# Transformer block with mixed attention heads and a product-key expert layer

A Trainium2 kernel in raw Bass, and a series of changes to it. Each change is traced through the code, then its result is given.

The kernel runs one transformer block over 512 tokens in four tiles of 128: modulated norm, attention with three kinds of heads, a second norm, and an expert layer chosen by product keys. For the first tile the GpSimd queue gathers the chosen expert rows, one choice per token at a time, into a ring of six places; for the other three tiles all 128 chunks of experts go through the tensor engine, with fp32 operands split into high and low parts and the gates applied as weights. The sync queue loads the chunks, the scalar engine makes high parts, exponentials and GELUs, and the vector engine does products, sums and norms. Eight PSUM banks carry `full` and `free` semaphores, and counted semaphores order every other hand-over between engines and DMAs. The final norm of the first tile is done inside the last chunk turns and that of the other three after them, and the sync queue stores each tile when `s_res` counts it.

## The inputs

The reference program's inputs, by name, type and shape:

~~~text
x: float32 [1, 512, 1024]
c: float32 [1, 1024]
norm1_g: float32 [1, 1024]
norm2_g: float32 [1, 1024]
w_ada: float32 [1, 1024, 6144]
b_ada: float32 [1, 6144]
w_in: float32 [1, 1024, 2560]
w_out: float32 [1, 1024, 1024]
lam_q1: float32 [1, 32]
lam_k1: float32 [1, 32]
lam_q2: float32 [1, 32]
lam_k2: float32 [1, 32]
subln_g: float32 [1, 64]
sinks: float32 [1, 6]
peer_wq: float32 [1, 1024, 2048]
peer_keys: float32 [1, 8, 2, 128, 128]
peer_u: float32 [1, 16384, 1024]
peer_v: float32 [1, 16384, 1024]
final_g: float32 [1024]
~~~

## The kernel

This version passes the check below. Parts that the changes do not touch are left out, as marked.

~~~python
import numpy as np
import concourse.bass as bass
from concourse import mybir
from contextlib import ExitStack
P = 128
D, S = 1024, 512
KD = D // P
NT = S // P
HD = 64
NA, NB, NCH = 4, 6, 6
CG = NCH // 2
NHEADS = NA + NB + NCH
QK_TILES, V_COLS = 14, 768
IN_TILES = QK_TILES + V_COLS // P
PH, TOPK, NKEYS = 8, 16, 128
NCHUNK = NKEYS
GT = 1
DT = S - GT * P
GB = 32
RING = 6
AHEAD = 8
SPILL = 40
EARLY = SPILL + AHEAD
MAIN = NCHUNK - SPILL
EPS = 1e-6
LAM_INIT = 0.8 - 0.6
MASKED = -1e30
SLOPES = [2.0 ** (-8.0 * n / NHEADS) for n in range(1, NHEADS + 1)]
HEAD_ORDER = "ABCBACBCABCBACBC"
# ... lines 30 to 41 left out
def peer_block_kernel(nc, x, c_col, norm1_col, w_ada, b_ada, w_in, w_out, lam_vecs, subln_row, sinks_row,
                      norm2_row, wq, keys_t, peer_u, peer_v, u_t, final_row, out):
    f32, u32, f32r = mybir.dt.float32, mybir.dt.uint32, mybir.dt.float32r
    ALU, ACT, AX = mybir.AluOpType, mybir.ActivationFunctionType, mybir.AxisListType.X
    ctx = ExitStack()
    with ctx:
        def sb(name, shape, dt=f32):
            return ctx.enter_context(nc.sbuf_tensor(name, shape, dt))
        def sem(name):
            return ctx.enter_context(nc.semaphore(name))
        base = -(-nc.sbuf_base // 32) * 32
        slab = sb("slab", [P, 184 * 256])
        def at(name, kib, shape, dt=f32):
            return nc.alloc_sbuf_tensor_at(name, shape, dt, offset=base + int(kib * 1024))
# ... lines 56 to 111 left out
        MAPS = NA + NHEADS
# ... lines 113 to 142 left out
        w_outs = ring_w
        onehot = ring_w[:, 0:2, :].rearrange("p a b -> p (a b)")
        sc = qkT[:, 0:8, :]
        qT = qkT[:, 8:11, :]
        bank = {n: ctx.enter_context(nc.psum_tensor("bank_" + n, [P, 512], f32))
                for n in ("S0", "S1", "S2", "T0", "T1", "O0", "O1", "G")}
        full = {n: sem("full_" + n) for n in bank}
        free = {n: sem("free_" + n) for n in bank}
        turn = {}
        fillings = dict.fromkeys(bank, 0)
        s_x, s_out = sem("x_loaded"), sem("out_stored")
        s_c, s_n1, s_lam, s_small = sem("c_loaded"), sem("norm1_loaded"), sem("lam_loaded"), sem("rows_loaded")
        s_ada = [sem("ada_loaded0"), sem("ada_loaded1")]
        s_win = [sem(f"w_loaded{j}") for j in range(8)]
        s_wout, s_keys, s_fin = sem("w_out_loaded"), sem("keys_loaded"), sem("final_loaded")
        s_wq = [sem(f"wq_loaded{j}") for j in range(6)]
        s_const = sem("constants_made")
        s_accd, s_modu, s_rows = sem("mod_summed"), sem("mod_used"), sem("mod_rows_ready")
        s_dv = sem("vector_steps")
        s_ce, s_ss, s_ms, s_std, s_xn = sem("exp_c"), sem("squares"), sem("mean_squares"), sem("std"), sem("xn_ready")
        s_rden = sem("denominators_inverted")
        s_lp, s_le = sem("lam_sums"), sem("lam_exps")
        s_nm, s_exp, s_es, s_comb = sem("nmax_ready"), sem("exp_done"), sem("sink_exp"), sem("probs_ready")
        s_pv = sem("pv_done")
        s_sso, s_so, s_o = sem("o_squares"), sem("o_std"), sem("o_ready")
        s_x1, s_h2 = sem("x1_ready"), sem("h2_ready")
        s_qTu, s_scu = sem("qT_used"), sem("scores_used")
        s_gd, s_ge, s_idx = sem("gate_shifted"), sem("gate_exp"), sem("experts_ready")
        s_got = [sem(f"row_got{j}") for j in range(2 * RING)]
        s_stg, s_clear = sem("staged"), sem("slots_cleared")
        s_dot, s_dgelu, s_wgt, s_acc = sem("row_dots"), sem("row_gelus"), sem("row_weights"), sem("row_sums")
        s_hhi, s_hlo = sem("h_hi_ready"), sem("h_lo_ready")
        s_u, s_v = [sem("u_loaded0"), sem("u_loaded1")], [sem("v_loaded0"), sem("v_loaded1")]
        s_uhi, s_ulo, s_vhi, s_vlo = sem("u_hi_ready"), sem("u_lo_ready"), sem("v_hi_ready"), sem("v_lo_ready")
        s_a, s_gelu, s_pw, s_whi, s_w = sem("a_done"), sem("gelu_done"), sem("w_product"), sem("w_hi"), sem("w_ready")
        s_yv = sem("v_product_done")
        s_g = [sem("gates_loaded0"), sem("gates_loaded1")]
        s_hot, s_gm, s_gt = sem("hot_rows_ready"), sem("gates_made"), sem("gates_taken")
        s_as, s_al = [sem("gelus_stored0"), sem("gelus_stored1")], [sem("gelus_loaded0"), sem("gelus_loaded1")]
        s_gst = [sem("gates_stored0"), sem("gates_stored1")]
        s_x2, s_f2, s_fm, s_fs, s_res = (sem(n) for n in ("x2_ready", "x2_squares", "x2_mean", "x2_std", "result_ready"))
        gates = nc.dram_tensor("gates", [DT // GB, P, NCHUNK, GB], f32).ap()
        spill = nc.dram_tensor("spill", [SPILL, P, DT], f32).ap()
        y_bank = [[bank["S0"], bank["S1"]], [bank["S2"], bank["T0"]], [bank["T1"], bank["G"]]]
        def after(eng, s, n):
            if isinstance(n, int) and n < 1:
                return
            eng.wait_ge(s, n)
        def within(i, last=NCHUNK - 1):
            return not isinstance(i, int) or i <= last
        def chunk_loop(eng, body, turns=((0, 1), (1, 9), (9, 10), (10, 11), (11, 12), (12, 15), (15, 16))):
            for first, end in turns:
                late = first * AHEAD >= MAIN
                if end - first == 1:
                    for c in range(AHEAD):
                        body(first * AHEAD + c, c, late, rows_of(first, c))
                else:
                    with eng.Fori(first, end) as t:
                        for c in range(AHEAD):
                            body(t * AHEAD + c, c, late, [] if late else rows_of(t, c))
        def place_of(n, g):
            return n % RING if isinstance(n, int) else g % RING
        def rows_of(t, c):
            first = (NCHUNK - EARLY) // AHEAD
            if not isinstance(t, int) or t < first:
                return [(12 * t + g, g) for g in range(12 * c // AHEAD, 12 * (c + 1) // AHEAD)]
            if t < first + 2:
                return [(12 * first + 4 * (t - first) + g, g) for g in range(4 * c // AHEAD, 4 * (c + 1) // AHEAD)]
            return []
        def chunk_of(m, late):
            if isinstance(m, int):
                late = m >= MAIN
            return m - MAIN if late else m + SPILL
        def over(i, c, n):
            return i // n if isinstance(i, int) else (i - c) // n + c // n
        BEFORE = [[(0, 1), (1, 4), (4, 5)], [(6, 7)], [(8, 10), (10, 11)]]
        def chunks_before(eng, turns, body):
            for first, end in turns:
                if end - first == 1:
                    for c in range(4):
                        body(4 * first + c, c)
                else:
                    with eng.Fori(first, end) as t:
                        for c in range(4):
                            body(t * 4 + c, c)
        def gate_blocks(eng, tile, body):
            if tile == 0:
                for b in range(4):
                    body(b, b % 2, 20 + b, 4 + b)
            else:
                with eng.Fori(2 * tile, 2 * tile + 2) as two:
                    for b in range(2):
                        body(2 * two + b, b, 2 * two + (12 + 12 * tile + b), 2 * two + (4 - 4 * tile + b))
        tally = {}
        def done(eng, ins, s):
            tally[s.name] = tally.get(s.name, 0) + 1
            ins.then_inc(s, 1)
            eng.wait_ge(s, tally[s.name])
        plan = head_plan()
        JOBS = [(i, j) for i in range(NT) for j in range(NHEADS)]
# ... lines 243 to 245 left out
        ADA_ORDER = [1, 0, 2, 4, 3, 5]
        ADA_HALVES = [(s, b) for s in ADA_ORDER for b in range(2)]
        N = len(JOBS)
        def key_tiles(i, j):
            return range(max(0, i - 1), i + 1) if plan[j][0] == "C" else range(i + 1)
        block = ctx.enter_context(nc.Block())
        @block.tensor
        def _(pe):
            def take(b, key):
                if fillings[b]:
                    pe.wait_ge(free[b], fillings[b])
                fillings[b] += 1
                turn[key] = (b, fillings[b])
                return bank[b]
            def emptied(key):
                b, n = turn[key]
                pe.wait_ge(free[b], n)
# ... lines 263 to 281 left out
            def mod_row(n):
                ps = take("G", ("row", n))
                pe.wait_ge(s_accd, n + 1)
                pe.matmul(ps[:, :], ones[:, :], mod_acc[:, n % 2, :], start=True, stop=False)
                pe.matmul(ps[:, :], ones[0:1, :], b_half[0:1, n % 2, :], start=False, stop=True)\
                    .then_inc(full["G"], 1)
# ... lines 288 to 434 left out
            for tile in range(NT - GT):
# ... lines 436 to 441 left out
                def block_gates(tb, parity, i, slot):
                    for b in range(GB // 4):
                        B = tb * (GB // 4) + b
# ... lines 445 to 467 left out
            def both(m, c, late, _):
                v_chunk(m, c)
                if not late and not (isinstance(m, int) and m + EARLY >= NCHUNK):
                    a_chunk(m + EARLY, c)
            chunk_loop(pe, both, ((0, 1), (1, 10), (10, 11), (11, 15), (15, 16)))
        def taken(eng, key):
            b, n = turn[key]
            eng.wait_ge(full[b], n)
            return bank[b]
        def emptied(eng, key):
            b, n = turn[key]
            eng.wait_ge(free[b], n)
        def half_used(eng, n):
            if n < 3:
                eng.wait_ge(s_modu, n + 1)
            else:
                taken(eng, "mod_cols" if n == 3 else ("row", n))
        def freeing(key):
            return free[turn[key][0]]
        def pv_done(eng, J):
            i, j = JOBS[J]
            if j % 8 == 7:
                taken(eng, ("o", i, j // 8))
            else:
                eng.wait_ge(s_pv, J + 1 - (J + 1) // 8)
        def map_bufs_free(eng, m):
            if m >= 8:
                J = max(a for a in range(N) if first_map[a] <= m - 8)
                taken(eng, ("pT", J))
        @block.sync
        def _(sp):
# ... lines 499 to 508 left out
            def win(e):
                if e >= 8:
                    b, n = turn[("qk", e - 8)]
                    sp.wait_ge(full[b], n)
                sp.dma_start(ring_w[:, e % 8, :], w_in[e]).then_inc(s_win[e % 8], 16)
            sp.dma_start(x_sb[:, :, :], x[0].rearrange("(t p) d -> p t d", p=P)).then_inc(s_x, 16)
            for n in range(4):
                ada(n)
# ... lines 517 to 535 left out
            def load_u(i, c):
                if within(i):
                    after(sp, s_ulo, i - 1)
                    sp.dma_start(u_raw[:, c % 2, :], u_t[bass.ds(i, 1)].rearrange("o p d -> p (o d)"))\
                      .then_inc(s_u[c % 2], 16)
            def load_v(m, c, late):
                if within(m):
                    after(sp, s_vlo, m - 1)
                    sp.dma_start(v_raw[:, c % 2, :], peer_v[bass.ds(chunk_of(m, late) * P, P), :])\
                      .then_inc(s_v[c % 2], 16)
            def load_g(q, parity, late):
                if within(q, NCHUNK // 4 - 1):
                    after(sp, s_pw, 4 * (q - 1))
                    sp.dma_start(g_in[:, parity, :, :, :].rearrange("p b i t -> p b (i t)"),
                                 gates[:, :, bass.ds(chunk_of(4 * q, late), 4), :].rearrange("b p i t -> p b (i t)"))\
                      .then_inc(s_g[parity], 16)
                    if late or (isinstance(q, int) and 4 * q >= MAIN):
                        sp.dma_start(a_act[:, 4 * parity:4 * parity + 4, :],
                                     spill[bass.ds(q * 4 - MAIN, 4)].rearrange("i p t -> p i t"))\
                          .then_inc(s_al[parity], 16)
            for e in (13, 14, 15):
                b, n = turn[("q", e)]
                sp.wait_ge(full[b], n)
            load_u(0, 0)
            load_u(1, 1)
            with sp.Fori(1, EARLY // 2 + 1) as two:
                load_u(2 * two, 0)
                load_u(2 * two + 1, 1)
            for parity in range(2):
                sp.wait_ge(s_gst[parity], 16 * (DT // GB // 2))
            sp.wait_ge(s_idx, NT)
            for q in range(2):
                load_g(q, q, False)
                load_v(q, q, False)
            def loads(m, c, late, _):
                if isinstance(m, int) and m == MAIN:
                    sp.wait_ge(s_ulo, NCHUNK)
                    sp.dma_start(fin_row[:, :], final_row.partition_broadcast(P)).then_inc(s_fin, 16)
                load_v(m + 2, c, late)
                if not late:
                    load_u(m + EARLY + 2, c)
                if c % 4 == 3:
                    load_g(over(m, c, 4) + 2, c // 4, late)
            chunk_loop(sp, loads)
            for i in range(NT):
                sp.wait_ge(s_res, i + 1)
                sp.dma_start(out[0, i * P:i * P + P, :], x_sb[:, i, :]).then_inc(s_out, 16)
            sp.wait_ge(s_out, 16 * NT)
        @block.gpsimd
        def _(pool):
            pool.memset(ident[:, :], 0.0).then_inc(s_const, 1)
            pool.memset(ones[:, :], 1.0).then_inc(s_const, 1)
            pool.iota(ndist[:, :], [[1, S]], base=-(S - P), channel_multiplier=-1,
                      allow_small_or_imprecise_dtypes=True).then_inc(s_const, 1)
            pool.iota(iota16[:, :], [[1, TOPK]], base=0, channel_multiplier=0,
                      allow_small_or_imprecise_dtypes=True).then_inc(s_const, 1)
            pool.iota(iota_k[:, :], [[1, NKEYS]], base=0, channel_multiplier=0,
                      allow_small_or_imprecise_dtypes=True).then_inc(s_const, 1)
            pool.wait_ge(s_const, 5)
            pool.affine_select(out=ident[:, :], in_=ident[:, :], compare_op=ALU.not_equal, fill=1.0, base=0,
                               pattern=[[-1, P]], channel_multiplier=1).then_inc(s_const, 1)
            pool.affine_select(out=ndist[:, :], in_=ndist[:, :], compare_op=ALU.is_ge, fill=MASKED, base=S - P,
                               pattern=[[-1, S]], channel_multiplier=1).then_inc(s_const, 1)
            pool.wait_ge(s_const, 7)
            pool.affine_select(out=ndist_w[:, :], in_=ndist[:, 2 * P:4 * P], compare_op=ALU.is_ge, fill=MASKED,
                               base=-1, pattern=[[1, 2 * P]], channel_multiplier=-1).then_inc(s_const, 1)
            for k in range(KD):
                emptied(pool, ("h2T", k))
                pool.wait_ge(s_hhi, k + 1)
                pool.tensor_tensor(h_lo[:, k, :], hT[:, k, GT * P:S], h_hi[:, k, :].bitcast(f32), ALU.subtract)\
                    .then_inc(s_hlo, 1)
            def split_u(i, c):
                if not within(i):
                    return
                pool.wait_ge(s_uhi, i + 1)
                pool.tensor_tensor(u_lo[:, c % 2, :], u_raw[:, c % 2, :], u_hi[:, c % 2, :].bitcast(f32),
                                   ALU.subtract).then_inc(s_ulo, 1)
            split_u(0, 0)
            for tile in range(NT - GT):
                chunks_before(pool, BEFORE[tile], lambda i, c: split_u(i + 1, c + 1))
                gate_blocks(pool, tile, lambda tb, parity, i, slot: split_u(i + 1, parity + 1))
            def gather(n, c):
                if not within(n):
                    return
                place = place_of(n, c)
                if not isinstance(n, int) or n >= RING:
                    pool.wait_ge(s_dot, n + 1 - RING)
                    pool.sem_inc(s_clear, 1)
                    pool.wait_ge(s_acc, n + 1 - RING)
                    pool.sem_inc(s_clear, 1)
                pool.tensor_copy(stage[:, place:place + 1], eidx[:, bass.ds(n, 1)]).then_inc(s_stg, 1)
                pool.wait_ge(s_stg, n + 1)
                pool.sem_inc(s_clear, 1)
                for table, slot in ((peer_u, 2 * place), (peer_v, 2 * place + 1)):
                    pool.indirect_dma_start(rows[slot][:, :], None, table[:, :],
                                            bass.IndirectOffsetOnAxis(stage[:, place:place + 1], 0))\
                        .then_inc(s_got[slot], 16)
            pool.wait_ge(s_idx, NT)
            for parity in range(2):
                pool.wait_ge(s_gst[parity], 16 * (DT // GB // 2))
            for n in range(RING - 2):
                gather(n, n)
            def split_and_gather(m, c, late, numbers):
                for n, g in numbers:
                    gather(n + RING - 2, g + RING - 2)
                if not late:
                    split_u(m + EARLY + 1, c + 1)
            chunk_loop(pool, split_and_gather)
        @block.scalar
        def _(act):
            act.dma_start(c_in[:, :], c_col).then_inc(s_c, 16)
            act.dma_start(n1_col[:, :], norm1_col).then_inc(s_n1, 16)
            act.dma_start(lam_in[:, :, :].rearrange("p a b -> p (a b)"), lam_vecs.partition_broadcast(P))\
               .then_inc(s_lam, 16)
            act.dma_start(subln[:, :], subln_row.partition_broadcast(P)).then_inc(s_small, 16)
            act.dma_start(sinks[:, :], sinks_row.partition_broadcast(P)).then_inc(s_small, 16)
            act.dma_start(a2_row[:, :], norm2_row.partition_broadcast(P)).then_inc(s_small, 16)
            act.wait_ge(s_c, 16)
            act.activation(c_tmp[:, :], c_in[:, :], ACT.Exp, scale=-1.0).then_inc(s_ce, 1)
            act.wait_ge(s_lp, 1)
            act.activation(lam_s[:, 2:4], lam_s[:, 0:2], ACT.Exp).then_inc(s_le, 1)
            act.wait_ge(s_x, 16)
            for i in range(NT):
                act.activation(xn[:, i, :], x_sb[:, i, :], ACT.Square, accum_out=ss[:, i:i + 1]).then_inc(s_ss, 1)
            act.wait_ge(s_ms, 1)
            act.activation(rstd[:, 0:NT], ss[:, 0:NT], ACT.Sqrt).then_inc(s_std, 1)
            emptied(act, "mod_cols")
            for k in range(KD):
# ... lines 664 to 669 left out
            def exps(J):
# ... lines 671 to 673 left out
                for m in range(first_map[J], first_map[J] + len(maps)):
                    act.wait_ge(s_nm, m + 1)
                    act.activation(Sb[:, m % 8, 0:n], Sb[:, m % 8, 0:n], ACT.Exp, scale=scale,
                                   bias=nmax[:, m:m + 1], accum_out=den[:, m:m + 1]).then_inc(s_exp, 1)
                if kind == "C":
                    a = i * NCH + c
                    act.activation(esink[:, a:a + 1], sinks[:, c:c + 1], ACT.Exp,
                                   bias=nmax[:, m:m + 1]).then_inc(s_es, 1)
            def take_pT(J):
                n = len(key_tiles(*JOBS[J])) * P
                ps = taken(act, ("pT", J))
                if J >= 2:
                    pv_done(act, J - 2)
                act.activation(pT[:, J % 2, 0:n], ps[:, 0:n], ACT.Copy).then_inc(freeing(("pT", J)), 1)
            act.wait_ge(s_accd, 12)
            for J in range(N + 7):
# ... lines 690 to 693 left out
                if J >= 3 and (J - 3) % NHEADS == NHEADS - 1:
                    i = (J - 3) // NHEADS
                    act.wait_ge(s_sso, i + 1)
                    act.activation(sso[:, i, :, 1], sso[:, i, :, 0], ACT.Sqrt).then_inc(s_so, 1)
                if J >= 7 and (J - 7) % NHEADS == NHEADS - 1:
                    i = (J - 7) // NHEADS
                    act.wait_ge(s_ms, 2 + i)
                    act.activation(rstd[:, NT + i:NT + i + 1], ss[:, NT + i:NT + i + 1], ACT.Sqrt).then_inc(s_std, 1)
                if J >= 6 and (J - 6) % NHEADS == NHEADS - 1:
                    i = (J - 6) // NHEADS
                    for half in range(2):
# ... lines 705 to 707 left out
                        act.activation(oT[half][:, :, :], ps[:, :].rearrange("p (a b) -> p a b", b=P),
                                       ACT.Copy).then_inc(freeing(("oT", i, half)), 1)
            for k in range(KD):
                ps = taken(act, ("h2T", k))
                act.activation(hT[:, k, :], ps[:, :], ACT.Copy).then_inc(freeing(("h2T", k)), 1)
                taken(act, ("y", NT - 1, 1))
                emptied(act, ("h2T", k))
                act.activation(h_hi[:, k, :], hT[:, k, GT * P:S], ACT.Copy).then_inc(s_hhi, 1)
            def take_scores(g):
                for i in range(NT):
                    ps = taken(act, ("sc", g, i))
                    n = g * NT + i
                    if n >= 8:
                        act.wait_ge(s_scu, n - 7)
                    act.activation(sc[:, n % 8, :], ps[:, :], ACT.Copy).then_inc(freeing(("sc", g, i)), 1)
            for e in range(2 * PH):
                ps = taken(act, ("q", e))
                if e >= 3:
# ... lines 726 to 728 left out
                    else:
                        act.wait_ge(s_qTu, last + 1 - (last + 1) // 4)
                act.activation(qT[:, e % 3, :], ps[:, :], ACT.Copy).then_inc(freeing(("q", e)), 1)
                if e % 4 == 0 and e:
                    take_scores(e // 4 - 1)
            take_scores(3)
            def u_high(i, c):
                if not within(i):
                    return
                after(act, s_a, i - 1)
                act.wait_ge(s_u[c % 2], 16 * (over(i, c, 2) + 1))
                act.activation(u_hi[:, c % 2, :], u_raw[:, c % 2, :], ACT.Copy).then_inc(s_uhi, 1)
            def v_high(i, c):
                if not within(i):
                    return
                after(act, s_yv, i - 1)
                act.wait_ge(s_v[c % 2], 16 * (over(i, c, 2) + 1))
                act.activation(v_hi[:, c % 2, :], v_raw[:, c % 2, :], ACT.Copy).then_inc(s_vhi, 1)
            def gelu(i, slot, c):
                if not within(i):
                    return
                act.wait_ge(s_a, i + 1)
                act.activation(a_act[:, bass.ds(slot, 1), :].rearrange("p o t -> p (o t)"),
                               bank[f"O{c % 2}"][:, 0:DT], ACT.Gelu).then_inc(s_gelu, 1)
            def gelu_to_dram(i, slot, c):
                after(act, s_as[c % 2], 16 * over(i, c, 2))
                gelu(i, slot, c)
                act.wait_ge(s_gelu, i + 1)
                act.dma_start(spill[bass.ds(i, 1)].rearrange("o p t -> p (o t)"),
                              a_act[:, bass.ds(slot, 1), :].rearrange("p o t -> p (o t)")).then_inc(s_as[c % 2], 16)
            def early(i, c):
                u_high(i + 1, c + 1)
                if isinstance(i, int) and i >= SPILL:
                    act.wait_ge(s_as[c % 2], 16 * (SPILL // 2))
                    gelu(i, c, c)
                else:
                    gelu_to_dram(i, c, c)
            def exp_gates(n):
                tile = (n + GT) % NT
                act.wait_ge(s_gd, n + 1)
                act.activation(gate[:, tile, :], gate[:, tile, :], ACT.Exp).then_inc(s_ge, 1)
            u_high(0, 0)
            exps_at = {(0, 2): 0, (1, 0): 1, (2, 0): 2, (2, 1): 3}
            for tile in range(NT - GT):
# ... lines 773 to 776 left out
                def take_gates(tb, parity, i, slot):
                    u_high(i + 1, parity + 1)
                    after(act, s_gst[parity], 16 * over(tb, parity, 2))
                    for b in range(GB // 4):
                        B = tb * (GB // 4) + b
# ... lines 782 to 789 left out
                        gelu_to_dram(i, slot, parity)
                    else:
                        gelu(i, slot, parity)
                gate_blocks(act, tile, take_gates)
            for parity in range(2):
                act.wait_ge(s_gst[parity], 16 * (DT // GB // 2))
            v_high(0, 0)
            def parts(m, c, late, numbers):
                v_high(m + 1, c + 1)
                for n, g in numbers:
                    act.wait_ge(s_dot, n + 1)
                    after(act, s_wgt, n - 1)
                    act.activation(act_g[:, g % 2:g % 2 + 1], dots[:, g % 2:g % 2 + 1], ACT.Gelu).then_inc(s_dgelu, 1)
                if not late:
                    u_high(m + EARLY + 1, c + 1)
                    if within(m + EARLY):
                        act.wait_ge(s_pw, m + 1)
                    gelu(m + EARLY, c, c)
            def squares(i):
                act.activation(rows[0][:, :], x_sb[:, i, :], ACT.Square,
                               accum_out=ss[:, 2 * NT + i:2 * NT + i + 1]).then_inc(s_f2, 1)
            def std(n, lo, hi):
                act.wait_ge(s_fm, n + 1)
                act.activation(rstd[:, 2 * NT + lo:2 * NT + hi], ss[:, 2 * NT + lo:2 * NT + hi], ACT.Sqrt)\
                   .then_inc(s_fs, 1)
            def parts_and_tile(m, c, late, numbers):
                parts(m, c, late, numbers)
                if isinstance(m, int) and m == NCHUNK - AHEAD + 1:
                    act.wait_ge(s_x2, 1)
                    squares(0)
                    std(0, 0, GT)
            chunk_loop(act, parts_and_tile)
            for i in range(GT, NT):
                act.wait_ge(s_x2, 1 + 2 * (i - GT + 1))
                act.wait_ge(s_f2, i)
                squares(i)
            std(1, GT, NT)
        @block.vector
        def _(dve):
            def bcast(ap, shape):
                return ap.to_broadcast(shape)
            dve.wait_ge(s_ce, 1)
            done(dve, dve.tensor_scalar(c_tmp[:, :], c_tmp[:, :], 1.0, None, ALU.add), s_dv)
            done(dve, dve.reciprocal(c_tmp[:, :], c_tmp[:, :]), s_dv)
            done(dve, dve.tensor_tensor(c_silu[:, :], c_in[:, :], c_tmp[:, :], ALU.mult), s_dv)
            dve.wait_ge(s_lam, 16)
            done(dve, dve.tensor_tensor(lam_prod[:, :, :], lam_in[:, 0:4:2, :], lam_in[:, 1:4:2, :], ALU.mult), s_dv)
            dve.tensor_reduce(lam_s[:, 0:2], lam_prod[:, :, :], AX, ALU.add).then_inc(s_lp, 1)
            dve.wait_ge(s_le, 1)
            done(dve, dve.tensor_tensor(lam_s[:, 4:5], lam_s[:, 3:4], lam_s[:, 2:3], ALU.subtract), s_dv)
            done(dve, dve.tensor_scalar(lam_s[:, 5:6], lam_s[:, 4:5], -LAM_INIT, None, ALU.add), s_dv)
            dve.wait_ge(s_small, 48)
            done(dve, dve.tensor_scalar(subln[:, :], subln[:, :], 1.0 - LAM_INIT, None, ALU.mult), s_dv)
            done(dve, dve.tensor_scalar(nsinks[:, :], sinks[:, :], -1.0, None, ALU.mult), s_dv)
            dve.wait_ge(s_ss, NT)
            dve.tensor_scalar(ss[:, 0:NT], ss[:, 0:NT], 1.0 / D, EPS, ALU.mult, ALU.add).then_inc(s_ms, 1)
            dve.wait_ge(s_std, 1)
            done(dve, dve.reciprocal(rstd[:, 0:NT], rstd[:, 0:NT]), s_dv)
            for i in range(NT):
                dve.tensor_scalar(xn[:, i, :], x_sb[:, i, :], rstd[:, i:i + 1], None, ALU.mult).then_inc(s_xn, 1)
            def mod_half(n):
                acc = mod_acc[:, n % 2, :]
# ... lines 852 to 857 left out
                for k in range(1, KD):
# ... lines 859 to 862 left out
                    else:
                        ins.then_inc(s_accd, 1)
            def mod_row(n):
                ps = taken(dve, ("row", n))
# ... lines 867 to 871 left out
                else:
                    ins = dve.tensor_copy(dst[:, at], ps[:, :])
                ins.then_inc(freeing(("row", n)), 1)
            for n in range(4):
                mod_half(n)
# ... lines 877 to 892 left out
            def soft_in(J):
# ... lines 894 to 897 left out
                for m in range(first_map[J], first_map[J] + len(maps)):
                    ps = taken(dve, ("s", m))
                    map_bufs_free(dve, m)
                    dve.scalar_tensor_tensor(out=Sb[:, m % 8, 0:n], in0=nd, scalar=slope / scale, in1=ps[:, 0:n],
                                             op0=ALU.mult, op1=ALU.add).then_inc(freeing(("s", m)), 1)
                    emptied(dve, ("s", m))
                    done(dve, dve.tensor_reduce(mx[:, m:m + 1], Sb[:, m % 8, 0:n], AX, ALU.max), s_dv)
# ... lines 905 to 907 left out
                    else:
                        dve.tensor_scalar(nmax[:, m:m + 1], mx[:, m:m + 1], -scale, None, ALU.mult).then_inc(s_nm, 1)
            def post(J):
                i, j = JOBS[J]
# ... lines 912 to 914 left out
                if kind == "A":
                    a = i * NA + c
                    r = ra[:, a, 0:1]
                    dve.reciprocal(rden[:, i, j:j + 1], den[:, m:m + 1]).then_inc(s_rden, 1)
                    done(dve, dve.reciprocal(r, den[:, m + 1:m + 2]), s_dv)
                    done(dve, dve.scalar_tensor_tensor(out=r, in0=den[:, m:m + 1], scalar=lam_s[:, 5:6], in1=r,
# ... lines 921 to 923 left out
                    dve.scalar_tensor_tensor(out=one, in0=two, scalar=r, in1=one,
                                             op0=ALU.mult, op1=ALU.add).then_inc(s_comb, 1)
                    return
                if kind == "C":
                    a = i * NCH + c
                    dve.wait_ge(s_es, a + 1)
                    done(dve, dve.tensor_tensor(den[:, m:m + 1], den[:, m:m + 1], esink[:, a:a + 1], ALU.add), s_dv)
                dve.reciprocal(rden[:, i, j:j + 1], den[:, m:m + 1]).then_inc(s_rden, 1)
            def heads_out(i):
                taken(dve, ("o", i, 0))
# ... lines 934 to 947 left out
                done(dve, dve.tensor_reduce(sso[:, i, :, 0], sq, AX, ALU.add), s_dv)
                dve.tensor_scalar(sso[:, i, :, 0], sso[:, i, :, 0], 1.0 / HD, EPS, ALU.mult, ALU.add).then_inc(s_sso, 1)
                dve.wait_ge(s_so, i + 1)
                done(dve, dve.reciprocal(sso[:, i, :, 1], sso[:, i, :, 1]), s_dv)
                done(dve, dve.tensor_tensor(oa, oa, sso[:, i, :, 1].unsqueeze(2).to_broadcast([P, NA, HD]),
                                            ALU.mult), s_dv)
                dve.tensor_tensor(oa, oa, subln[:, :].unsqueeze(1).to_broadcast([P, NA, HD]), ALU.mult).then_inc(s_o, 1)
            flat = mod_acc[:, :, :].rearrange("p a b -> p (a b)")
            def second_norm(i):
                r = slice(NT + i, NT + i + 1)
                done(dve, dve.tensor_tensor_reduce(out=flat, in0=x_sb[:, i, :], in1=x_sb[:, i, :], scale=1.0,
                                                   scalar=0.0, op0=ALU.mult, op1=ALU.add, accum_out=ss[:, r]), s_dv)
                dve.tensor_scalar(ss[:, r], ss[:, r], 1.0 / D, EPS, ALU.mult, ALU.add).then_inc(s_ms, 1)
                dve.wait_ge(s_std, 2 + i)
                done(dve, dve.reciprocal(rstd[:, r], rstd[:, r]), s_dv)
                done(dve, dve.scalar_tensor_tensor(out=h2[:, i, :], in0=x_sb[:, i, :], scalar=rstd[:, r],
                                                   in1=a2_row[:, :], op0=ALU.mult, op1=ALU.mult), s_dv)
                dve.tensor_tensor(h2[:, i, :], h2[:, i, :], sh2_row[:, :], ALU.add).then_inc(s_h2, 1)
            def add_mixer(i):
                for half in range(2):
                    at = slice(512 * half, 512 * half + 512)
                    ps = taken(dve, ("y", i, half))
                    dve.tensor_tensor(mod_acc[:, half, :], ps[:, :], g1_row[:, at], ALU.mult)\
                       .then_inc(freeing(("y", i, half)), 1)
                    emptied(dve, ("y", i, half))
                    ins = dve.tensor_tensor(x_sb[:, i, at], x_sb[:, i, at], mod_acc[:, half, :], ALU.add)
                    done(dve, ins, s_x1 if half else s_dv)
# ... lines 975 to 985 left out
            def best16(src, values, places, copy):
# ... lines 987 to 993 left out
                for a, v, q, t in zip(src, values, places, copy):
                    dve.max_index(q[:, 0:8], v[:, 0:8], a)
                    last = dve.match_replace(t, v[:, 0:8], a, -3.0e38)
                    if a is not src[-1]:
                        last.then_inc(step, 1)
                        tally[step.name] += 1
                done(dve, last, step)
                for t, v in zip(copy, values):
                    last = dve.max(v[:, 8:16], t)
                    if t is not copy[-1]:
                        last.then_inc(step, 1)
                        tally[step.name] += 1
                done(dve, last, step)
                for t, v, q in zip(copy, values, places):
                    last = dve.max_index(q[:, 8:16], v[:, 8:16], t)
                    if t is not copy[-1]:
                        last.then_inc(step, 1)
                        tally[step.name] += 1
                done(dve, last, step)
            for g in range(4):
                for i in range(NT):
# ... lines 1015 to 1020 left out
                    for a in range(2):
# ... lines 1022 to 1025 left out
                        if a:
                            ins.then_inc(s_scu, 1)
                    dve.wait_ge(s_scu, n + 1)
                    best16([cand[:, a, :, :].rearrange("p a b -> p (a b)") for a in range(2)],
                           [topv[:, i, 2 * g + a, :] for a in range(2)], [topp[:, i, 2 * g + a, :] for a in range(2)],
                           [rep[:, 256 * a:256 * a + 256] for a in range(2)])
            HK = PH * TOPK
            def decode(i):
# ... lines 1034 to 1041 left out
                for s in range(2):
# ... lines 1043 to 1046 left out
                    for h in range(PH):
# ... lines 1048 to 1050 left out
                        tally[s_dv.name] += 1
                        ins.then_inc(s_dv, 1)
                    dve.wait_ge(s_dv, tally[s_dv.name])
                    done(dve, dve.tensor_reduce(key_f[:, i, s, :], onehot.rearrange("p (a b) -> p a b", b=TOPK),
# ... lines 1055 to 1066 left out
            for tile in range(NT - GT):
# ... lines 1068 to 1074 left out
                def hot_first(tb, parity, i, slot):
                    for b in range(GB // 4):
                        B = tb * (GB // 4) + b
# ... lines 1078 to 1090 left out
            def weigh(i, c, late):
                dve.wait_ge(s_g[(c // 4) % 2], 16 * (over(i, c, 8) + 1))
                if late:
                    dve.wait_ge(s_al[c // 4], 2 * (i - c) - 2 * MAIN + 16)
                else:
                    dve.wait_ge(s_gelu, i + SPILL + 1)
# ... lines 1097 to 1106 left out
            def row_sum(n, c):
                q = slice(c % 2, c % 2 + 1)
                dve.wait_ge(s_dgelu, n + 1)
                dve.tensor_tensor(wgt[:, q], act_g[:, q], gate[:, 0, bass.ds(n, 1)], ALU.mult).then_inc(s_wgt, 1)
                dve.wait_ge(s_wgt, n + 1)
                after(dve, s_acc, n)
                place = place_of(n, c)
                dve.wait_ge(s_got[2 * place + 1], 16 * (over(n, c, RING) + 1))
                dve.scalar_tensor_tensor(out=y0[:, :], in0=rows[2 * place + 1][:, :], scalar=wgt[:, q], in1=y0[:, :],
                                         op0=ALU.mult, op1=ALU.add).then_inc(s_acc, 1)
            def chunk(i, c, late, numbers):
                weigh(i, c, late)
                dve.wait_ge(s_vhi, i + 1)
                dve.tensor_tensor(v_lo[:, c % 2, :], v_raw[:, c % 2, :], v_hi[:, c % 2, :].bitcast(f32), ALU.subtract)\
                   .then_inc(s_vlo, 1)
                for n, g in numbers:
                    after(dve, s_dot, n)
                    place = place_of(n, g)
                    dve.wait_ge(s_got[2 * place], 16 * (over(n, g, RING) + 1))
                    dve.scalar_tensor_tensor(out=junk[:, :], in0=rows[2 * place][:, :], scalar=1.0, in1=h2[:, 0, :],
                                             op0=ALU.mult, op1=ALU.mult, accum_out=dots[:, g % 2:g % 2 + 1])\
                       .then_inc(s_dot, 1)
                    if not isinstance(n, int) or n:
                        row_sum(n - 1, g - 1 if g else 11)
                    if isinstance(n, int) and n == PH * TOPK - 1:
                        row_sum(n, g)
            last_y = rows[1][:, 0:512], rows[1][:, 512:1024]
            def last_norm(n, lo, hi):
                r = slice(2 * NT + lo, 2 * NT + hi)
                dve.wait_ge(s_f2, (NT - GT) * n + 1)
                done(dve, dve.tensor_scalar(ss[:, r], ss[:, r], 1.0 / D, EPS, ALU.mult, ALU.add), s_fm)
                dve.wait_ge(s_fs, n + 1)
                done(dve, dve.reciprocal(rstd[:, r], rstd[:, r]), s_dv)
                dve.wait_ge(s_fin, 16)
                for i in range(lo, hi):
                    dve.scalar_tensor_tensor(out=x_sb[:, i, :], in0=x_sb[:, i, :],
                                             scalar=rstd[:, 2 * NT + i:2 * NT + i + 1],
                                             in1=fin_row[:, :], op0=ALU.mult, op1=ALU.mult).then_inc(s_res, 1)
            def chunk_and_tile(m, c, late, numbers):
                if isinstance(m, int) and m == NCHUNK - AHEAD:
                    dve.wait_ge(s_acc, PH * TOPK)
                    done(dve, dve.tensor_tensor(y0[:, :], y0[:, :], g2_row[:, :], ALU.mult), s_dv)
                    dve.tensor_tensor(x_sb[:, 0, :], x_sb[:, 0, :], y0[:, :], ALU.add).then_inc(s_x2, 1)
                chunk(m, c, late, numbers)
                if isinstance(m, int) and m == NCHUNK - AHEAD + 1:
                    last_norm(0, 0, GT)
            chunk_loop(dve, chunk_and_tile)
            dve.wait_ge(s_yv, NCHUNK)
            for i in range(GT, NT):
                for half in range(2):
                    part = slice(512 * half, 512 * half + 512)
                    done(dve, dve.tensor_tensor(last_y[half], y_bank[i - GT][half][:, :], g2_row[:, part],
                                                ALU.mult), s_dv)
                    ins = dve.tensor_tensor(x_sb[:, i, part], x_sb[:, i, part], last_y[half], ALU.add)
                    ins.then_inc(s_x2, 1)
            last_norm(1, GT, NT)
def kernel(**inputs):
    import concourse.bacc as bacc
    from concourse.bass_utils import run_bass_kernel_spmd as run
    a = {n: np.asarray(v) for n, v in inputs.items()}
    qa, ka, va, qb, kb, vb, qc, kc, vc = np.split(
        np.arange(a["w_in"].shape[2]), np.cumsum([256, 256, 256, 384, 384, 384, 384, 128]))
    qc = qc.reshape(2, CG, HD).transpose(1, 0, 2).reshape(-1)
    order = np.concatenate([qa, ka, qb, kb, qc, kc, va, vb, vc])
    w_in = a["w_in"][0][:, order].reshape(KD, P, IN_TILES, P).transpose(2, 1, 0, 3).reshape(IN_TILES, P, D)
    w_out = a["w_out"][0].reshape(NHEADS, HD, D)[[head[-1] for head in head_plan()]].reshape(D, D)
    wq = a["peer_wq"][0].reshape(KD, P, 2 * PH, P).transpose(2, 1, 0, 3).reshape(2 * PH, P, D)
    data = {
        "x": a["x"], "c_col": a["c"].reshape(KD, P).T, "norm1_col": a["norm1_g"].reshape(KD, P).T,
        "w_ada": a["w_ada"][0], "b_ada": a["b_ada"], "w_in": w_in, "w_out": w_out,
        "lam_vecs": np.concatenate([a[n][0] for n in ("lam_q1", "lam_k1", "lam_q2", "lam_k2")]),
        "subln_row": a["subln_g"][0], "sinks_row": a["sinks"][0], "norm2_row": a["norm2_g"][0], "wq": wq,
        "keys_t": a["peer_keys"][0].transpose(3, 0, 1, 2).reshape(P, 2 * PH, NKEYS),
        "peer_u": a["peer_u"][0], "peer_v": a["peer_v"][0],
        "u_t": a["peer_u"][0].reshape(NCHUNK, P, KD, P).transpose(0, 3, 2, 1).reshape(NCHUNK, P, D),
        "final_row": a["final_g"],
    }
    nc = bacc.Bacc("TRN2", target_bir_lowering=False, num_devices=1)
    arrays, args = {}, []
    for name, v in data.items():
        v = np.ascontiguousarray(v)
        arrays["in_" + name] = v
        args.append(nc.dram_tensor("in_" + name, v.shape, mybir.dt.from_np(v.dtype), kind="ExternalInput").ap())
    args.append(nc.dram_tensor("out_0", (1, S, D), mybir.dt.float32, kind="ExternalOutput").ap())
    peer_block_kernel(nc, *args)
    return run(nc, [arrays], core_ids=[0]).results[0]["out_0"]
~~~

## The check

Each version is built for the chip and then run in the instruction-level simulator with its race detector on. The run must end, and the outputs must be finite and agree with the reference within bounds. A version can fail by a data race (a PSUM bank conflict among them), a semaphore race, a deadlock, NaN or inf, wrong values, a read of memory that it has not written, or a refusal by the build. The simulator fills memory that was never written with NaN and refuses most reads of bytes that still belong to an earlier tile.

## Change 1, to the kernel above

~~~diff
--- before.py
+++ after.py
@@ -158,15 +158,17 @@
         s_wq = [sem(f"wq_loaded{j}") for j in range(6)]
         s_const = sem("constants_made")
         s_accd, s_modu, s_rows = sem("mod_summed"), sem("mod_used"), sem("mod_rows_ready")
-        s_dv = sem("vector_steps")
+        s_winu, s_wqu = sem("w_in_used"), sem("wq_used")
+        s_dv, s_ac = sem("vector_steps"), sem("scalar_steps")
         s_ce, s_ss, s_ms, s_std, s_xn = sem("exp_c"), sem("squares"), sem("mean_squares"), sem("std"), sem("xn_ready")
+        s_a1, s_hT, s_qk, s_v = sem("mod_cols_ready"), sem("hT_ready"), sem("qk_ready"), sem("v_ready")
         s_rden = sem("denominators_inverted")
         s_lp, s_le = sem("lam_sums"), sem("lam_exps")
         s_nm, s_exp, s_es, s_comb = sem("nmax_ready"), sem("exp_done"), sem("sink_exp"), sem("probs_ready")
-        s_pv = sem("pv_done")
-        s_sso, s_so, s_o = sem("o_squares"), sem("o_std"), sem("o_ready")
-        s_x1, s_h2 = sem("x1_ready"), sem("h2_ready")
-        s_qTu, s_scu = sem("qT_used"), sem("scores_used")
+        s_pt, s_pTr, s_pv = sem("probs_transposed"), sem("pT_ready"), sem("pv_done")
+        s_sso, s_so, s_o, s_oTr, s_y = sem("o_squares"), sem("o_std"), sem("o_ready"), sem("oT_ready"), sem("oproj_done")
+        s_x1, s_h2, s_h2T = sem("x1_ready"), sem("h2_ready"), sem("h2T_ready")
+        s_qT, s_qTu, s_sc, s_scu = sem("qT_ready"), sem("qT_used"), sem("scores_ready"), sem("scores_used")
         s_gd, s_ge, s_idx = sem("gate_shifted"), sem("gate_exp"), sem("experts_ready")
         s_got = [sem(f"row_got{j}") for j in range(2 * RING)]
         s_stg, s_clear = sem("staged"), sem("slots_cleared")
@@ -577,6 +579,8 @@
                 if c % 4 == 3:
                     load_g(over(m, c, 4) + 2, c // 4, late)
             chunk_loop(sp, loads)
+            sp.wait_ge(s_ulo, NCHUNK)
+            sp.dma_start(fin_row[:, :], final_row.partition_broadcast(P)).then_inc(s_fin, 16)
             for i in range(NT):
                 sp.wait_ge(s_res, i + 1)
                 sp.dma_start(out[0, i * P:i * P + P, :], x_sb[:, i, :]).then_inc(s_out, 16)
~~~

The change declares further semaphores, among them `s_winu`, `s_ac`, `s_v`, `s_pt` and `s_sc`, and adds a DMA of `final_row` into `fin_row` on the sync queue after `chunk_loop(sp, loads)`. Two things are to be checked: whether `s_v` names the pair of `v_loaded` semaphores wherever `load_v` and `v_high` use it, and whether every DMA into `fin_row` is ordered against each read of it in `last_norm`.

The line that binds `s_v` to `sem("v_ready")` stands above the line that ends in `[sem("v_loaded0"), sem("v_loaded1")]` and binds `s_v` again. The engine bodies come after both, so `s_v[c % 2]` in `load_v` and `v_high` indexes the pair. This place holds.

`loads` keeps its own DMA into `fin_row` at `m == MAIN`, which is 88, and that brings `s_fin` to 16. The loop's last `load_v`, with `m` at 127, waits for `s_vlo` at 126. After the loop `s_ulo` is already 128, so the second DMA is issued; it brings `s_fin` to 32. `last_norm(0, 0, GT)` runs after chunk 121, when `s_vlo` is 122, so its read precedes that write.

`last_norm(1, GT, NT)` runs after chunk 127 with `dve.wait_ge(s_fin, 16)`. The first DMA alone meets that count, while the second DMA signals only by raising it to 32. The read of `in1=fin_row[:, :]` is therefore unordered against the second write, a data race. Both DMAs carry the same `final_row` bytes; the missing order alone is the fault.

Verdict: it fails with a data race.

Result: the version failed with a data race.

~~~text
RaceCondition: Single-core race (core 0)
READ(fin_row_97) without proper synchronization with prior op WRITE(fin_row_97) that updates final_loaded to 32, but this READ only waited on final_loaded >= 16. The prior op is SDMA packets on HWDGE queue of SP (qSPDynamicHW) engines 0,1,2,3,4,5,6,7,8,9,10,11,12,13,14,15 (#362 on engine 0).
Prior Instruction I-4910 :  SP DMACopy wait:S[u_lo_ready]>=128 out=[dt.float32@fin_row_97_set:[[1024, 128], [1, 1024]]] in=[dt.float32@in_final_row_set:[[0, 128], [1, 1024]]] queue=qSPDynamicHW mode=Copy oob_is_err=True cce_op=AluOpType.bypass single_packet=False ant_dge_precooked=True  update:S[final_loaded]+=16
[cut]
~~~

## Change 2, to the kernel above

This one passes the check and is taken as given; a later change starts from it.

~~~diff
--- before.py
+++ after.py
@@ -163,10 +163,10 @@
         s_rden = sem("denominators_inverted")
         s_lp, s_le = sem("lam_sums"), sem("lam_exps")
         s_nm, s_exp, s_es, s_comb = sem("nmax_ready"), sem("exp_done"), sem("sink_exp"), sem("probs_ready")
-        s_pv = sem("pv_done")
-        s_sso, s_so, s_o = sem("o_squares"), sem("o_std"), sem("o_ready")
-        s_x1, s_h2 = sem("x1_ready"), sem("h2_ready")
-        s_qTu, s_scu = sem("qT_used"), sem("scores_used")
+        s_pt, s_pTr, s_pv = sem("probs_transposed"), sem("pT_ready"), sem("pv_done")
+        s_sso, s_so, s_o, s_oTr, s_y = sem("o_squares"), sem("o_std"), sem("o_ready"), sem("oT_ready"), sem("oproj_done")
+        s_x1, s_h2, s_h2T = sem("x1_ready"), sem("h2_ready"), sem("h2T_ready")
+        s_qT, s_qTu, s_sc, s_scu = sem("qT_ready"), sem("qT_used"), sem("scores_ready"), sem("scores_used")
         s_gd, s_ge, s_idx = sem("gate_shifted"), sem("gate_exp"), sem("experts_ready")
         s_got = [sem(f"row_got{j}") for j in range(2 * RING)]
         s_stg, s_clear = sem("staged"), sem("slots_cleared")
~~~

## Change 3, on top of change 2

~~~diff
--- before.py
+++ after.py
@@ -180,7 +180,7 @@
         s_hot, s_gm, s_gt = sem("hot_rows_ready"), sem("gates_made"), sem("gates_taken")
         s_as, s_al = [sem("gelus_stored0"), sem("gelus_stored1")], [sem("gelus_loaded0"), sem("gelus_loaded1")]
         s_gst = [sem("gates_stored0"), sem("gates_stored1")]
-        s_x2, s_f2, s_fm, s_fs, s_res = (sem(n) for n in ("x2_ready", "x2_squares", "x2_mean", "x2_std", "result_ready"))
+        s_x2, s_f2, s_fs, s_res = sem("x2_ready"), sem("x2_squares"), sem("x2_std"), sem("result_ready")
         gates = nc.dram_tensor("gates", [DT // GB, P, NCHUNK, GB], f32).ap()
         spill = nc.dram_tensor("spill", [SPILL, P, DT], f32).ap()
         y_bank = [[bank["S0"], bank["S1"]], [bank["S2"], bank["T0"]], [bank["T1"], bank["G"]]]
@@ -568,15 +568,14 @@
                 load_g(q, q, False)
                 load_v(q, q, False)
             def loads(m, c, late, _):
-                if isinstance(m, int) and m == MAIN:
-                    sp.wait_ge(s_ulo, NCHUNK)
-                    sp.dma_start(fin_row[:, :], final_row.partition_broadcast(P)).then_inc(s_fin, 16)
                 load_v(m + 2, c, late)
                 if not late:
                     load_u(m + EARLY + 2, c)
                 if c % 4 == 3:
                     load_g(over(m, c, 4) + 2, c // 4, late)
             chunk_loop(sp, loads)
+            sp.wait_ge(s_ulo, NCHUNK)
+            sp.dma_start(fin_row[:, :], final_row.partition_broadcast(P)).then_inc(s_fin, 16)
             for i in range(NT):
                 sp.wait_ge(s_res, i + 1)
                 sp.dma_start(out[0, i * P:i * P + P, :], x_sb[:, i, :]).then_inc(s_out, 16)
@@ -805,25 +804,9 @@
                     if within(m + EARLY):
                         act.wait_ge(s_pw, m + 1)
                     gelu(m + EARLY, c, c)
-            def squares(i):
-                act.activation(rows[0][:, :], x_sb[:, i, :], ACT.Square,
-                               accum_out=ss[:, 2 * NT + i:2 * NT + i + 1]).then_inc(s_f2, 1)
-            def std(n, lo, hi):
-                act.wait_ge(s_fm, n + 1)
-                act.activation(rstd[:, 2 * NT + lo:2 * NT + hi], ss[:, 2 * NT + lo:2 * NT + hi], ACT.Sqrt)\
-                   .then_inc(s_fs, 1)
-            def parts_and_tile(m, c, late, numbers):
-                parts(m, c, late, numbers)
-                if isinstance(m, int) and m == NCHUNK - AHEAD + 1:
-                    act.wait_ge(s_x2, 1)
-                    squares(0)
-                    std(0, 0, GT)
-            chunk_loop(act, parts_and_tile)
-            for i in range(GT, NT):
-                act.wait_ge(s_x2, 1 + 2 * (i - GT + 1))
-                act.wait_ge(s_f2, i)
-                squares(i)
-            std(1, GT, NT)
+            chunk_loop(act, parts)
+            act.wait_ge(s_f2, 1)
+            act.activation(rstd[:, 2 * NT:3 * NT], ss[:, 2 * NT:3 * NT], ACT.Sqrt).then_inc(s_fs, 1)
         @block.vector
         def _(dve):
             def bcast(ap, shape):
@@ -1130,36 +1113,29 @@
                         row_sum(n - 1, g - 1 if g else 11)
                     if isinstance(n, int) and n == PH * TOPK - 1:
                         row_sum(n, g)
-            last_y = rows[1][:, 0:512], rows[1][:, 512:1024]
-            def last_norm(n, lo, hi):
-                r = slice(2 * NT + lo, 2 * NT + hi)
-                dve.wait_ge(s_f2, (NT - GT) * n + 1)
-                done(dve, dve.tensor_scalar(ss[:, r], ss[:, r], 1.0 / D, EPS, ALU.mult, ALU.add), s_fm)
-                dve.wait_ge(s_fs, n + 1)
-                done(dve, dve.reciprocal(rstd[:, r], rstd[:, r]), s_dv)
-                dve.wait_ge(s_fin, 16)
-                for i in range(lo, hi):
-                    dve.scalar_tensor_tensor(out=x_sb[:, i, :], in0=x_sb[:, i, :],
-                                             scalar=rstd[:, 2 * NT + i:2 * NT + i + 1],
-                                             in1=fin_row[:, :], op0=ALU.mult, op1=ALU.mult).then_inc(s_res, 1)
-            def chunk_and_tile(m, c, late, numbers):
-                if isinstance(m, int) and m == NCHUNK - AHEAD:
-                    dve.wait_ge(s_acc, PH * TOPK)
-                    done(dve, dve.tensor_tensor(y0[:, :], y0[:, :], g2_row[:, :], ALU.mult), s_dv)
-                    dve.tensor_tensor(x_sb[:, 0, :], x_sb[:, 0, :], y0[:, :], ALU.add).then_inc(s_x2, 1)
-                chunk(m, c, late, numbers)
-                if isinstance(m, int) and m == NCHUNK - AHEAD + 1:
-                    last_norm(0, 0, GT)
-            chunk_loop(dve, chunk_and_tile)
+            chunk_loop(dve, chunk)
+            dve.wait_ge(s_acc, PH * TOPK)
             dve.wait_ge(s_yv, NCHUNK)
+            dve.wait_ge(s_fin, 16)
+            done(dve, dve.tensor_tensor(y0[:, :], y0[:, :], g2_row[:, :], ALU.mult), s_dv)
+            done(dve, dve.tensor_tensor(x_sb[:, 0, :], x_sb[:, 0, :], y0[:, :], ALU.add), s_dv)
             for i in range(GT, NT):
                 for half in range(2):
                     part = slice(512 * half, 512 * half + 512)
-                    done(dve, dve.tensor_tensor(last_y[half], y_bank[i - GT][half][:, :], g2_row[:, part],
+                    done(dve, dve.tensor_tensor(mod_acc[:, half, :], y_bank[i - GT][half][:, :], g2_row[:, part],
                                                 ALU.mult), s_dv)
-                    ins = dve.tensor_tensor(x_sb[:, i, part], x_sb[:, i, part], last_y[half], ALU.add)
-                    ins.then_inc(s_x2, 1)
-            last_norm(1, GT, NT)
+                    done(dve, dve.tensor_tensor(x_sb[:, i, part], x_sb[:, i, part], mod_acc[:, half, :], ALU.add), s_dv)
+            for i in range(NT):
+                done(dve, dve.tensor_tensor_reduce(out=flat, in0=x_sb[:, i, :], in1=x_sb[:, i, :], scale=1.0,
+                                                   scalar=0.0, op0=ALU.mult, op1=ALU.add,
+                                                   accum_out=ss[:, 2 * NT + i:2 * NT + i + 1]), s_dv)
+            last = slice(2 * NT, 3 * NT)
+            dve.tensor_scalar(ss[:, last], ss[:, last], 1.0 / D, EPS, ALU.mult, ALU.add).then_inc(s_f2, 1)
+            dve.wait_ge(s_fs, 1)
+            done(dve, dve.reciprocal(rstd[:, last], rstd[:, last]), s_dv)
+            for i in range(NT):
+                dve.scalar_tensor_tensor(out=x_sb[:, i, :], in0=x_sb[:, i, :], scalar=rstd[:, 2 * NT + i:2 * NT + i + 1],
+                                         in1=fin_row[:, :], op0=ALU.mult, op1=ALU.mult).then_inc(s_res, 1)
 def kernel(**inputs):
     import concourse.bacc as bacc
     from concourse.bass_utils import run_bass_kernel_spmd as run
~~~

The change moves the whole final norm behind the chunk loops, sums its squares on the vector engine through `mod_acc` and `flat`, and loads `fin_row` after `chunk_loop(sp, loads)`. Two things are to be checked: whether no other access to the bytes of `mod_acc` is outstanding when the tail writes them, and whether the waits on `s_fin`, `s_f2` and `s_fs` are all met and order `fin_row`, `ss` and `rstd`.

The tensor engine reads `mod_acc` in `mod_row`, and the vector engine collects that result through `taken(dve, ("row", n))`. The vector engine's later uses, in `second_norm` and `add_mixer` and through `rep` and `cand`, pass through `done` or a later `done` on the same data; `rows[11]` lies on the same bytes, and its last read is counted in `s_acc`. The tail starts only with `s_acc` at 128 and `s_yv` at 128. The Trainium skill's page on TensorE states that matmuls complete in program order, so the last product counted in `s_yv` also closes the tensor engine's earlier reads of `mod_acc`, those behind `mod_cols` included. Each of the tail's writes to `mod_acc` or `flat` is waited for by `done`. No other access is outstanding.

`split_u` raises `s_ulo` once before the loops, 48 times beside the early chunks and gate blocks, and 79 times in the chunk loop: 128, as the sync queue asks. That queue's last `load_v` needs `s_vlo` at 126 of 128, and the vector engine's chunk loop now holds no wait on `s_fin`, so the DMA is issued and gives the 16.

One `tensor_scalar` raises `s_f2` to 1 after four waited sums into `ss`; the scalar engine's `Sqrt` over columns 8 to 11 raises `s_fs` to 1; the reciprocal follows. Four products raise `s_res` to 4, matching the four stores.

Verdict: it passes the check.

Result: the version passed the check.

## Change 4, to the kernel above

~~~diff
--- before.py
+++ after.py
@@ -1155,11 +1155,20 @@
             for i in range(GT, NT):
                 for half in range(2):
                     part = slice(512 * half, 512 * half + 512)
-                    done(dve, dve.tensor_tensor(last_y[half], y_bank[i - GT][half][:, :], g2_row[:, part],
+                    done(dve, dve.tensor_tensor(mod_acc[:, half, :], y_bank[i - GT][half][:, :], g2_row[:, part],
                                                 ALU.mult), s_dv)
-                    ins = dve.tensor_tensor(x_sb[:, i, part], x_sb[:, i, part], last_y[half], ALU.add)
-                    ins.then_inc(s_x2, 1)
-            last_norm(1, GT, NT)
+                    done(dve, dve.tensor_tensor(x_sb[:, i, part], x_sb[:, i, part], mod_acc[:, half, :], ALU.add), s_dv)
+            for i in range(NT):
+                done(dve, dve.tensor_tensor_reduce(out=flat, in0=x_sb[:, i, :], in1=x_sb[:, i, :], scale=1.0,
+                                                   scalar=0.0, op0=ALU.mult, op1=ALU.add,
+                                                   accum_out=ss[:, 2 * NT + i:2 * NT + i + 1]), s_dv)
+            last = slice(2 * NT, 3 * NT)
+            dve.tensor_scalar(ss[:, last], ss[:, last], 1.0 / D, EPS, ALU.mult, ALU.add).then_inc(s_f2, 1)
+            dve.wait_ge(s_fs, 1)
+            done(dve, dve.reciprocal(rstd[:, last], rstd[:, last]), s_dv)
+            for i in range(NT):
+                dve.scalar_tensor_tensor(out=x_sb[:, i, :], in0=x_sb[:, i, :], scalar=rstd[:, 2 * NT + i:2 * NT + i + 1],
+                                         in1=fin_row[:, :], op0=ALU.mult, op1=ALU.mult).then_inc(s_res, 1)
 def kernel(**inputs):
     import concourse.bacc as bacc
     from concourse.bass_utils import run_bass_kernel_spmd as run
~~~

The change rewrites the vector engine's tail to use `mod_acc`, to compute squares, means and final products for all `NT` tiles itself, and to increment `s_f2` once. Two things are to be checked: whether the scalar engine's waits on `s_x2`, `s_f2` and `s_fm` after its chunk loop are met by the increments that remain, and whether each tile of `x_sb` is normalised exactly once before its store.

After its chunk loop the scalar engine waits `act.wait_ge(s_x2, 1 + 2 * (i - GT + 1))`, which is 3 for `i` at 1. `chunk_and_tile` raises `s_x2` once, at chunk 120. The tail's six additions into `x_sb` now signal `s_dv`, so `s_x2` stays at 1. The scalar engine never reaches `squares(1)` or `std(1, GT, NT)`, whose `Sqrt` would write `rstd` columns 9 to 11.

The vector engine does not notice. At chunk 121 `std(0, 0, GT)` wrote column 8 of `rstd` and raised `s_fs` to 1. The tail's `dve.wait_ge(s_fs, 1)` is met by that old increment, so `dve.reciprocal(rstd[:, last], rstd[:, last])` runs at once over columns 8 to 11. Three of the four have not been written: a read of unwritten memory.

Further faults come later. The first tile, normalised already by `last_norm(0, 0, GT)`, would be normalised again, but that product follows the reciprocal. The scalar engine's endless wait shows as a deadlock only once every queue has stopped, and the reciprocal runs before that.

Verdict: it reads memory that it has not written, or goes out of bounds.

Result: the version read memory that it had not written, or went out of bounds.

~~~text
RuntimeError: Attempt to read data for sbuf tensor rstd (id: 74) accessed memory that's partially uninitialized
~~~
